# A change to a kernel

A Trainium2 kernel in Tile. Each change is traced through the code before it is run; then its result is given, and at the end why.

## The reference

~~~python
import numpy as np
def setup_inputs():
    B, S, D = 8, 8192, 512
    return {
        "x": np.random.randn(B, S, D).astype(np.float32),
        "lengths": np.random.randint(16, S, size=(B,)).astype(np.int64),
        "w": np.random.randn(D, D).astype(np.float32),
    }
def reference(x, lengths, w):
    B, S, D = x.shape
    pos = np.arange(S)[None, :, None]
    mask = (pos < lengths[:, None, None]).astype(np.float32)
    masked = x * mask
    cs = np.cumsum(masked, axis=1)
    midpoints = (lengths // 2).clip(0)
    b_idx = np.arange(B)
    mid_features = cs[b_idx, midpoints, :]
    return np.matmul(mid_features[:, None, :], w).squeeze(1).astype(np.float32)
import numpy as _np_drawn
_drawn = setup_inputs
def setup_inputs():
    _np_drawn.random.seed(118111574)
    return _drawn()
~~~

## The kernel

This version passes the check below.

~~~python
from contextlib import ExitStack
import concourse.bass as bass
import concourse.tile as tile
from concourse import mybir
from concourse._compat import with_exitstack
F32 = mybir.dt.float32
I32 = mybir.dt.int32
ALU = mybir.AluOpType
ds = bass.ds
P = 128
@with_exitstack
def kernel_body(
    ctx: ExitStack,
    tc: tile.TileContext,
    x: bass.AP,
    lengths: bass.AP,
    w: bass.AP,
    out: bass.AP,
):
    nc = tc.nc
    ctx.enter_context(nc.allow_non_contiguous_dma(reason="lengths"))
    B, S, D = x.shape
    G = 4
    BLK = P * G
    NB = S // 2 // BLK
    KC = D // P
    STEP = 32
    xf = x.rearrange("b s d -> (b s) d")
    lens_words = lengths.tensor.reshape([B]).bitcast(I32).ap().rearrange("(o t) -> o t", o=1)
    ctx.enter_context(tc.tile_critical(no_gpsimd_drain=True))
    def sb(name, shape, dt=F32):
        return ctx.enter_context(nc.sbuf_tensor(name, shape, dt))
    def ps(name, shape):
        return ctx.enter_context(nc.psum_tensor(name, shape, F32))
    def sem(name):
        return tc.alloc_semaphore(name)
    xt = sb("xt", [P, 2, NB, G, D])
    rem = sb("rem", [P, B, G, D])
    wt = sb("wt", [P, KC, D])
    lens = sb("lens", [P, 2 * B], I32)
    cnt = sb("cnt", [P, B], I32)
    cap = sb("cap", [P, B], I32)
    row = sb("row", [P, 1], I32)
    mask = sb("mask", [P, B, B])
    sel = sb("sel", [P, 2 * B - 1])
    zero = sb("zero", [1, D])
    fold_i = sb("fold_i", [P, B], I32)
    fold = sb("fold", [P, B])
    s_sb = sb("s_sb", [P, D])
    mf_sb = sb("mf_sb", [P, KC, B])
    o_sb = sb("o_sb", [P, P])
    s_ps = ps("s_ps", [P, D])
    mf_ps = ps("mf_ps", [P, D])
    o_ps = ps("o_ps", [P, D])
    s_full = [[sem(f"full{b}_{k}") for k in range(NB)] for b in range(B)]
    s_rem = [[sem(f"rem{b}_{k}") for k in range(3)] for b in range(B)]
    s_free = [sem(f"free{b}") for b in range(B)]
    s_w, s_len, s_out = sem("w"), sem("len"), sem("out")
    s_pool, s_dve, s_pe = sem("pool"), sem("dve"), sem("pe")
    def counts(eng):
        regs = [eng.alloc_register(f"n_{eng.engine.name}_{i}") for i in range(2 * B)]
        eng.load(regs, lens_words)
        for b in range(B):
            length, n = regs[2 * b], regs[2 * b + 1]
            eng.reg_alu(n, length, 1, ALU.logical_shift_right)
            eng.reg_alu(n, n, 1, ALU.add)
            eng.reg_alu(n, n, length, ALU.min)
        return regs[1::2], regs[0]
    def whole_blocks(eng, n, body, k=0):
        if k < NB:
            with eng.If_cmp(n, BLK * (k + 1), "IS_GE"):
                body(k)
                whole_blocks(eng, n, body, k + 1)
    DVE_SEL, DVE_MASK = 3, 12
    block = ctx.enter_context(nc.Block(no_gpsimd_drain=True))
    @block.sync
    def _(sp):
        ns, t = counts(sp)
        def wait_free(b, k):
            if b >= 0:
                with sp.If_cmp(ns[b], BLK * (k + 1), "IS_GE"):
                    sp.wait_ge(s_free[b], k + 1)
                with sp.Else():
                    wait_free(b - 2, k)
        for b in range(B):
            def load_block(k):
                wait_free(b - 2, k)
                sp.dma_start(
                    out=xt[:, b % 2, k],
                    in_=x[b, k * BLK:(k + 1) * BLK].rearrange("(p g) d -> p g d", g=G),
                ).then_inc(s_full[b][k], 16)
            whole_blocks(sp, ns[b], load_block)
        def rows(b, first, count):
            return xf[ds(sp.snap(first) + b * S, count)]
        sp.wait_ge(s_pool, 1)
        for b in range(B):
            base = sp.alloc_register(f"base{b}")
            sp.reg_alu(t, ns[b], 256, ALU.bitwise_and)
            with sp.If_cmp(t, 1, "IS_GE"):
                sp.reg_alu(base, ns[b], ~(2 * 256 - 1), ALU.bitwise_and)
                sp.dma_start(
                    out=rem[:, b, 0:2],
                    in_=rows(b, base, 256).rearrange("(p g) d -> p g d", g=2),
                ).then_inc(s_rem[b][0], 16)
            sp.reg_alu(t, ns[b], 128, ALU.bitwise_and)
            with sp.If_cmp(t, 1, "IS_GE"):
                sp.reg_alu(base, ns[b], ~(2 * 128 - 1), ALU.bitwise_and)
                sp.dma_start(out=rem[:, b, 2], in_=rows(b, base, 128)).then_inc(s_rem[b][1], 16)
            sp.reg_alu(t, ns[b], 127, ALU.bitwise_and)
            sp.reg_alu(base, ns[b], ~127, ALU.bitwise_and)
            def load_last(lo, hi):
                if hi - lo == STEP:
                    sp.dma_start(out=rem[:hi, b, 3], in_=rows(b, base, hi)).then_inc(s_rem[b][2], 16)
                    return
                mid = (lo + hi) // 2
                with sp.If_cmp(t, mid, "IS_GT"):
                    load_last(mid, hi)
                with sp.Else():
                    load_last(lo, mid)
            with sp.If_cmp(t, 1, "IS_GE"):
                load_last(0, 128)
        sp.wait_ge(s_dve, DVE_MASK + 3)
        for j in range(0, 4, 2):
            sp.dma_start(out=out[:, j * P:(j + 1) * P], in_=o_sb[32 * j:32 * j + B]).then_inc(s_out, 16)
        sp.wait_ge(s_out, 64)
    @block.scalar
    def _(act):
        act.dma_start(out=lens[:], in_=lens_words.to_broadcast((P, 2 * B))).then_inc(s_len, 16)
        act.dma_start(out=wt[:], in_=w.rearrange("(kc p) d -> p kc d", p=P)).then_inc(s_w, 16)
        act.wait_ge(s_dve, DVE_MASK + 3)
        for j in range(1, 4, 2):
            act.dma_start(out=out[:, j * P:(j + 1) * P], in_=o_sb[32 * j:32 * j + B]).then_inc(s_out, 16)
    @block.gpsimd
    def _(pool):
        pool.memset(rem[:, :, 3], 0.0).then_inc(s_pool, 1)
        pool.iota(row[:], pattern=[[0, 1]], base=0, channel_multiplier=1)
        pool.iota(fold_i[:], pattern=[[-1, B]], base=128, channel_multiplier=1).then_inc(s_pool, 1)
    @block.vector
    def _(dve):
        done = 0
        def step(do, *args, **kw):
            nonlocal done
            if done:
                dve.wait_ge(s_dve, done)
            do(*args, **kw).then_inc(s_dve, 1)
            done += 1
        step(dve.memset, zero[:], 0.0)
        step(dve.memset, sel[:], 0.0)
        step(dve.memset, sel[:, B - 1:B], 1.0)
        assert done == DVE_SEL
        step(dve.memset, mask[:], 0.0)
        step(dve.memset, o_ps[:, :P], 0.0)
        dve.wait_ge(s_len, 16)
        step(dve.tensor_scalar, out=cnt[:], in0=lens[:, ::2], scalar1=1, scalar2=None,
             op0=ALU.logical_shift_right)
        step(dve.tensor_scalar, out=cap[:], in0=cnt[:], scalar1=1, scalar2=None, op0=ALU.add)
        step(dve.tensor_tensor, out=cnt[:], in0=cap[:], in1=lens[:, ::2], op=ALU.min)
        step(dve.tensor_scalar, out=cap[:], in0=cnt[:], scalar1=127, scalar2=None,
             op0=ALU.bitwise_and)
        dve.wait_ge(s_pool, 2)
        step(dve.tensor_tensor, out=mask[:].rearrange("p a b -> p (a b)")[:, ::B + 1], in0=cap[:],
             in1=row[:].to_broadcast((P, B)), op=ALU.is_gt)
        step(dve.tensor_scalar, out=cnt[:], in0=fold_i[:], scalar1=31, scalar2=None,
             op0=ALU.bitwise_and)
        step(dve.tensor_scalar, out=fold[:], in0=cnt[:], scalar1=0, scalar2=None, op0=ALU.is_equal)
        assert done == DVE_MASK
        dve.wait_ge(s_pe, 1)
        step(dve.tensor_copy, out=s_sb[:], in_=s_ps[:])
        dve.wait_ge(s_pe, 2)
        step(dve.tensor_copy, out=mf_sb[:].rearrange("p a b -> p (a b)"), in_=mf_ps[:, :KC * B])
        dve.wait_ge(s_pe, 3)
        step(dve.tensor_copy, out=o_sb[:], in_=o_ps[:, :P])
    @block.tensor
    def _(pe):
        ns, t = counts(pe)
        def add(j, weights, rows):
            return pe.matmul(s_ps[32 * j:32 * j + weights.shape[-1]], lhsT=weights, rhs=rows,
                             start=False, stop=False, skip_group_check=True,
                             tile_position=(0, 32 * j))
        pe.wait_ge(s_dve, DVE_SEL)
        for j in range(4):
            pe.matmul(s_ps[32 * j:32 * j + 32], lhsT=zero[:, :32], rhs=zero[:],
                      start=True, stop=False, skip_group_check=True, tile_position=(0, 32 * j))
        for b in range(B):
            one = sel[:, B - 1 - b:2 * B - 1 - b]
            def add_block(k):
                pe.wait_ge(s_full[b][k], 16)
                for j in range(G):
                    mm = add(j, one, xt[:, b % 2, k, j])
                mm.then_inc(s_free[b], 1)
            whole_blocks(pe, ns[b], add_block)
        pe.wait_ge(s_dve, DVE_MASK)
        for b in range(B):
            one = sel[:, B - 1 - b:2 * B - 1 - b]
            pe.reg_alu(t, ns[b], 256, ALU.bitwise_and)
            with pe.If_cmp(t, 1, "IS_GE"):
                pe.wait_ge(s_rem[b][0], 16)
                for j in range(2):
                    add(j, one, rem[:, b, j])
            pe.reg_alu(t, ns[b], 128, ALU.bitwise_and)
            with pe.If_cmp(t, 1, "IS_GE"):
                pe.wait_ge(s_rem[b][1], 16)
                add(2, one, rem[:, b, 2])
            pe.reg_alu(t, ns[b], 127, ALU.bitwise_and)
            with pe.If_cmp(t, 1, "IS_GE"):
                pe.wait_ge(s_rem[b][2], 16)
                add(3, mask[:, b], rem[:, b, 3])
        for j in range(4):
            mm = pe.matmul(s_ps[32 * j:32 * j + 32], lhsT=zero[:, :32], rhs=zero[:],
                           start=False, stop=True, skip_group_check=True,
                           tile_position=(0, 32 * j))
        mm.then_inc(s_pe, 1)
        pe.wait_ge(s_dve, DVE_MASK + 1)
        for kc in range(KC):
            mm = pe.matmul(mf_ps[:, kc * B:(kc + 1) * B], lhsT=s_sb[:, kc * P:(kc + 1) * P],
                           rhs=fold[:], start=True, stop=True)
        mm.then_inc(s_pe, 1)
        pe.wait_ge(s_dve, DVE_MASK + 2)
        pe.wait_ge(s_w, 16)
        for kc in range(KC):
            for j in range(4):
                mm = pe.matmul(o_ps[32 * j:32 * j + B, :P], lhsT=mf_sb[:, kc],
                               rhs=wt[:, kc, j * P:(j + 1) * P],
                               start=(kc == 0), stop=(kc == KC - 1), tile_position=(0, 32 * j))
        mm.then_inc(s_pe, 1)
_INS = ['x', 'lengths', 'w']
_OUTS = [((8, 512), 'float32')]
def kernel(**inputs):
    import numpy as _np
    import concourse.bacc as _bacc
    import concourse.tile as _tile
    from concourse import mybir as _mybir
    from concourse.bass_utils import run_bass_kernel_spmd as _run
    nc = _bacc.Bacc("TRN2", target_bir_lowering=False, num_devices=1)
    arrays, args = {}, []
    for name in _INS:
        a = _np.ascontiguousarray(inputs[name])
        if a.dtype.kind in "iu":
            a = a.astype(_np.int64)
        arrays[f"in_{name}_dram"] = a
        args.append(nc.dram_tensor(f"in_{name}_dram", a.shape, _mybir.dt.from_np(a.dtype), kind="ExternalInput").ap())
    for i, (shape, dtype) in enumerate(_OUTS):
        dt = _mybir.dt.from_np(_np.dtype(dtype))
        args.append(nc.dram_tensor(f"out_{i}_dram", shape, dt, kind="ExternalOutput").ap())
    with _tile.TileContext(nc) as tc:
        kernel_body(tc, *args)
    r = _run(nc, [arrays], core_ids=[0])
    got = tuple(r.results[0][f"out_{i}_dram"] for i in range(len(_OUTS)))
    return got[0]
~~~

## The check

Each version is built for the chip and then run in the instruction-level simulator with its race detector on. The run must end, and the outputs must be finite and agree with the reference within bounds. A version can fail by a data race, a semaphore race, a deadlock, NaN or inf, wrong values, a read of memory that it has not written, or a refusal by the build. The simulator fills memory that was never written with NaN and refuses most reads of bytes that still belong to an earlier tile. Tile gives a tile its slot at its first write; tiles of one tag take their slots in the order in which the code first writes them, while other ready work may be reordered; a deadlock over slots is found when the kernel is built.

## Change 1, to the kernel above

~~~diff
--- before.py
+++ after.py
@@ -6,7 +6,7 @@
 F32 = mybir.dt.float32
 I32 = mybir.dt.int32
 ALU = mybir.AluOpType
-ds = bass.ds
+AX = mybir.AxisListType
 P = 128
 @with_exitstack
 def kernel_body(
@@ -20,12 +20,19 @@
     nc = tc.nc
     ctx.enter_context(nc.allow_non_contiguous_dma(reason="lengths"))
     B, S, D = x.shape
-    G = 4
-    BLK = P * G
-    NB = S // 2 // BLK
+    U = 4
     KC = D // P
-    STEP = 32
-    xf = x.rearrange("b s d -> (b s) d")
+    R = 8
+    UB = S // U
+    FRONT, BACK = 2, 2
+    R0 = [P * U] * FRONT + [0] * (B - FRONT - BACK) + [P] * BACK
+    MOST = B * (S // 2 // U + 1)
+    C = -(-MOST // P)
+    C1 = 8
+    FAR = 1 << 17
+    K = [1 - r // U for r in R0]
+    JUMP = [UB + (R0[b + 1] - R0[b]) // U - K[b] for b in range(B - 1)] + [FAR]
+    xu = x.rearrange("b (q u) d -> (b q) (u d)", u=U)
     lens_words = lengths.tensor.reshape([B]).bitcast(I32).ap().rearrange("(o t) -> o t", o=1)
     ctx.enter_context(tc.tile_critical(no_gpsimd_drain=True))
     def sb(name, shape, dt=F32):
@@ -34,195 +41,281 @@
         return ctx.enter_context(nc.psum_tensor(name, shape, F32))
     def sem(name):
         return tc.alloc_semaphore(name)
-    xt = sb("xt", [P, 2, NB, G, D])
-    rem = sb("rem", [P, B, G, D])
+    xt = sb("xt", [P, R, U * D])
+    xf = sb("xf", [P, FRONT, U, D])
+    xb = sb("xb", [P, BACK, D])
     wt = sb("wt", [P, KC, D])
-    lens = sb("lens", [P, 2 * B], I32)
-    cnt = sb("cnt", [P, B], I32)
-    cap = sb("cap", [P, B], I32)
-    row = sb("row", [P, 1], I32)
-    mask = sb("mask", [P, B, B])
-    sel = sb("sel", [P, 2 * B - 1])
+    lens = sb("lens", [1, 2 * B], I32)
+    l8 = sb("l8", [1, B], I32)
+    l2 = sb("l2", [1, B], I32)
+    kk = sb("kk", [1, B])
+    negk = sb("negk", [1, B])
+    jump = sb("jump", [1, B])
+    row = sb("row", [1, 5 * B])
+    qk = sb("qk", [1, B])
+    mm_ = sb("mm_", [1, B])
+    total = sb("total", [1, 1], I32)
+    ones = sb("ones", [1, P])
     zero = sb("zero", [1, D])
+    p_i = sb("p_i", [P, 1], I32)
+    rank_i = sb("rank_i", [P, 1], I32)
+    rank_m = sb("rank_m", [P, 1], I32)
+    rank4 = sb("rank4", [P, 1])
+    rank = sb("rank", [P, 1])
+    q_i = sb("q_i", [P, C], I32)
+    v_i = sb("v_i", [P, C * U], I32)
+    f_i = sb("f_i", [P, U], I32)
+    q = sb("q", [P, C])
+    v4 = sb("v4", [P, C * U])
+    z = sb("z", [P, C, B + 1])
+    ge = sb("ge", [P, C, B])
+    idx = sb("idx", [P, C], I32)
+    early = sb("early", [P, C, U, B])
+    wc = sb("wc", [P, C, U, B])
+    wf = sb("wf", [P, FRONT, U, B])
+    wb = sb("wb", [P, BACK, B])
     fold_i = sb("fold_i", [P, B], I32)
+    fold_m = sb("fold_m", [P, B], I32)
     fold = sb("fold", [P, B])
     s_sb = sb("s_sb", [P, D])
     mf_sb = sb("mf_sb", [P, KC, B])
     o_sb = sb("o_sb", [P, P])
     s_ps = ps("s_ps", [P, D])
-    mf_ps = ps("mf_ps", [P, D])
+    mf_ps = [ps(f"mf_ps{k}", [P, D]) for k in range(KC)]
     o_ps = ps("o_ps", [P, D])
-    s_full = [[sem(f"full{b}_{k}") for k in range(NB)] for b in range(B)]
-    s_rem = [[sem(f"rem{b}_{k}") for k in range(3)] for b in range(B)]
-    s_free = [sem(f"free{b}") for b in range(B)]
-    s_w, s_len, s_out = sem("w"), sem("len"), sem("out")
-    s_pool, s_dve, s_pe = sem("pool"), sem("dve"), sem("pe")
-    def counts(eng):
-        regs = [eng.alloc_register(f"n_{eng.engine.name}_{i}") for i in range(2 * B)]
-        eng.load(regs, lens_words)
-        for b in range(B):
-            length, n = regs[2 * b], regs[2 * b + 1]
-            eng.reg_alu(n, length, 1, ALU.logical_shift_right)
-            eng.reg_alu(n, n, 1, ALU.add)
-            eng.reg_alu(n, n, length, ALU.min)
-        return regs[1::2], regs[0]
-    def whole_blocks(eng, n, body, k=0):
-        if k < NB:
-            with eng.If_cmp(n, BLK * (k + 1), "IS_GE"):
-                body(k)
-                whole_blocks(eng, n, body, k + 1)
-    DVE_SEL, DVE_MASK = 3, 12
-    block = ctx.enter_context(nc.Block(no_gpsimd_drain=True))
-    @block.sync
-    def _(sp):
-        ns, t = counts(sp)
-        def wait_free(b, k):
-            if b >= 0:
-                with sp.If_cmp(ns[b], BLK * (k + 1), "IS_GE"):
-                    sp.wait_ge(s_free[b], k + 1)
-                with sp.Else():
-                    wait_free(b - 2, k)
-        for b in range(B):
-            def load_block(k):
-                wait_free(b - 2, k)
-                sp.dma_start(
-                    out=xt[:, b % 2, k],
-                    in_=x[b, k * BLK:(k + 1) * BLK].rearrange("(p g) d -> p g d", g=G),
-                ).then_inc(s_full[b][k], 16)
-            whole_blocks(sp, ns[b], load_block)
-        def rows(b, first, count):
-            return xf[ds(sp.snap(first) + b * S, count)]
-        sp.wait_ge(s_pool, 1)
-        for b in range(B):
-            base = sp.alloc_register(f"base{b}")
-            sp.reg_alu(t, ns[b], 256, ALU.bitwise_and)
-            with sp.If_cmp(t, 1, "IS_GE"):
-                sp.reg_alu(base, ns[b], ~(2 * 256 - 1), ALU.bitwise_and)
-                sp.dma_start(
-                    out=rem[:, b, 0:2],
-                    in_=rows(b, base, 256).rearrange("(p g) d -> p g d", g=2),
-                ).then_inc(s_rem[b][0], 16)
-            sp.reg_alu(t, ns[b], 128, ALU.bitwise_and)
-            with sp.If_cmp(t, 1, "IS_GE"):
-                sp.reg_alu(base, ns[b], ~(2 * 128 - 1), ALU.bitwise_and)
-                sp.dma_start(out=rem[:, b, 2], in_=rows(b, base, 128)).then_inc(s_rem[b][1], 16)
-            sp.reg_alu(t, ns[b], 127, ALU.bitwise_and)
-            sp.reg_alu(base, ns[b], ~127, ALU.bitwise_and)
-            def load_last(lo, hi):
-                if hi - lo == STEP:
-                    sp.dma_start(out=rem[:hi, b, 3], in_=rows(b, base, hi)).then_inc(s_rem[b][2], 16)
-                    return
-                mid = (lo + hi) // 2
-                with sp.If_cmp(t, mid, "IS_GT"):
-                    load_last(mid, hi)
-                with sp.Else():
-                    load_last(lo, mid)
-            with sp.If_cmp(t, 1, "IS_GE"):
-                load_last(0, 128)
-        sp.wait_ge(s_dve, DVE_MASK + 3)
+    bc_ps = ps("bc_ps", [P, D])
+    s_full = [sem(f"full{k}") for k in range(R)]
+    s_front = [sem(f"front{k}") for k in range(FRONT)]
+    s_back = [sem(f"back{k}") for k in range(BACK)]
+    s_w = [sem(f"w{k}") for k in range(KC)]
+    s_len, s_out, s_pool, s_dve, s_pe, s_done, s_zero = (
+        sem(n) for n in ("len", "out", "pool", "dve", "pe", "done", "zero"))
+    def engine_body(eng, name):
+        eng.br(f"{name}_0")
+        return nc.body(f"{name}_0", valid_engines=[eng.engine])
+    END = "gather_end"
+    bodies = {}
+    def sync(sp):
+        sp.dma_start(out=xf[:, 0], in_=x[0, :P * U].rearrange("(p u) d -> p u d", u=U)).then_inc(
+            s_front[0], 16)
+        sp.dma_start(out=xf[:, 1], in_=x[1, :P * U].rearrange("(p u) d -> p u d", u=U)).then_inc(
+            s_front[1], 16)
+        sp.wait_ge(s_dve, marks["out"])
         for j in range(0, 4, 2):
             sp.dma_start(out=out[:, j * P:(j + 1) * P], in_=o_sb[32 * j:32 * j + B]).then_inc(s_out, 16)
         sp.wait_ge(s_out, 64)
-    @block.scalar
-    def _(act):
-        act.dma_start(out=lens[:], in_=lens_words.to_broadcast((P, 2 * B))).then_inc(s_len, 16)
-        act.dma_start(out=wt[:], in_=w.rearrange("(kc p) d -> p kc d", p=P)).then_inc(s_w, 16)
-        act.wait_ge(s_dve, DVE_MASK + 3)
+    def scalar(act):
+        act.dma_start(out=lens[:], in_=lens_words).then_inc(s_len, 16)
+        for k in range(R):
+            act.memzero(xt[:, k]).then_inc(s_zero, 1)
+        act.wait_ge(s_dve, marks["out"])
         for j in range(1, 4, 2):
             act.dma_start(out=out[:, j * P:(j + 1) * P], in_=o_sb[32 * j:32 * j + B]).then_inc(s_out, 16)
-    @block.gpsimd
-    def _(pool):
-        pool.memset(rem[:, :, 3], 0.0).then_inc(s_pool, 1)
-        pool.iota(row[:], pattern=[[0, 1]], base=0, channel_multiplier=1)
+    def gpsimd(pool):
+        pool.iota(rank_i[:], pattern=[[0, 1]], base=0, channel_multiplier=13)
+        pool.iota(q_i[:], pattern=[[P, C]], base=0, channel_multiplier=0)
+        pool.iota(p_i[:], pattern=[[0, 1]], base=0, channel_multiplier=1)
+        pool.iota(v_i[:], pattern=[[P * U, C], [1, U]], base=U, channel_multiplier=0)
+        pool.iota(f_i[:], pattern=[[1, U]], base=0, channel_multiplier=U)
         pool.iota(fold_i[:], pattern=[[-1, B]], base=128, channel_multiplier=1).then_inc(s_pool, 1)
-    @block.vector
-    def _(dve):
-        done = 0
+        def gather(c):
+            if c < R:
+                pool.wait_ge(s_zero, c + 1)
+            else:
+                pool.wait_ge(s_done, c - R + 1)
+            pool.indirect_dma_start(
+                out=xt[:, c % R], out_offset=None, in_=xu,
+                in_offset=bass.IndirectOffsetOnAxis(ap=idx[:, c:c + 1], axis=0),
+                bounds_check=B * UB - 1, oob_is_err=False,
+            ).then_inc(s_full[c % R], 16)
+        n = pool.alloc_register("n_pool")
+        pool.wait_ge(s_dve, marks["idx0"])
+        gather(0)
+        pool.load(n, total[:])
+        pool.wait_ge(s_dve, marks["idx"])
+        pool.br("gp_1")
+        with nc.body("gp_tail", valid_engines=[pool.engine]):
+            for k in range(BACK):
+                pool.dma_start(out=xb[:, k], in_=x[B - BACK + k, :P]).then_inc(s_back[k], 16)
+            for k in range(KC):
+                pool.dma_start(out=wt[:, k], in_=w[k * P:(k + 1) * P]).then_inc(s_w[k], 16)
+            pool.br(END)
+        for c in range(1, C):
+            with nc.body(f"gp_{c}", valid_engines=[pool.engine]):
+                pool.br_cmp(n, P * c, f"gp_go{c}", "gp_tail", "IS_GT")
+            with nc.body(f"gp_go{c}", valid_engines=[pool.engine]):
+                gather(c)
+                pool.br(f"gp_{c + 1}" if c + 1 < C else "gp_tail")
+    marks = {}
+    done = [0]
+    def vector(dve):
         def step(do, *args, **kw):
-            nonlocal done
-            if done:
-                dve.wait_ge(s_dve, done)
+            if done[0]:
+                dve.wait_ge(s_dve, done[0])
             do(*args, **kw).then_inc(s_dve, 1)
-            done += 1
+            done[0] += 1
+        def mark(name):
+            marks[name] = done[0]
+        tt = dve.tensor_tensor
+        ts = dve.tensor_scalar
+        def runs(values):
+            k = 0
+            while k < len(values):
+                e = k
+                while e < len(values) and values[e] == values[k]:
+                    e += 1
+                yield k, e, values[k]
+                k = e
         step(dve.memset, zero[:], 0.0)
-        step(dve.memset, sel[:], 0.0)
-        step(dve.memset, sel[:, B - 1:B], 1.0)
-        assert done == DVE_SEL
-        step(dve.memset, mask[:], 0.0)
-        step(dve.memset, o_ps[:, :P], 0.0)
+        step(dve.memset, ones[:], 1.0)
+        mark("ones")
+        for t, values in ((negk, [-a for a in K]), (kk, K), (jump, JUMP)):
+            for k, e, value in runs(values):
+                step(dve.memset, t[:, k:e], float(value))
+        dve.wait_ge(s_pool, 1)
+        step(ts, out=rank_m[:], in0=rank_i[:], scalar1=P - 1, scalar2=None, op0=ALU.bitwise_and)
+        step(ts, out=rank[:], in0=rank_m[:], scalar1=0.0, scalar2=None, op0=ALU.add)
+        step(ts, out=rank4[:], in0=rank_m[:], scalar1=float(U), scalar2=None, op0=ALU.mult)
+        step(ts, out=q[:], in0=q_i[:], scalar1=rank[:], scalar2=None, op0=ALU.add)
+        step(ts, out=z[:, :, B], in0=q[:], scalar1=float(R0[0] // U), scalar2=None, op0=ALU.add)
         dve.wait_ge(s_len, 16)
-        step(dve.tensor_scalar, out=cnt[:], in0=lens[:, ::2], scalar1=1, scalar2=None,
-             op0=ALU.logical_shift_right)
-        step(dve.tensor_scalar, out=cap[:], in0=cnt[:], scalar1=1, scalar2=None, op0=ALU.add)
-        step(dve.tensor_tensor, out=cnt[:], in0=cap[:], in1=lens[:, ::2], op=ALU.min)
-        step(dve.tensor_scalar, out=cap[:], in0=cnt[:], scalar1=127, scalar2=None,
-             op0=ALU.bitwise_and)
-        dve.wait_ge(s_pool, 2)
-        step(dve.tensor_tensor, out=mask[:].rearrange("p a b -> p (a b)")[:, ::B + 1], in0=cap[:],
-             in1=row[:].to_broadcast((P, B)), op=ALU.is_gt)
-        step(dve.tensor_scalar, out=cnt[:], in0=fold_i[:], scalar1=31, scalar2=None,
-             op0=ALU.bitwise_and)
-        step(dve.tensor_scalar, out=fold[:], in0=cnt[:], scalar1=0, scalar2=None, op0=ALU.is_equal)
-        assert done == DVE_MASK
+        step(ts, out=l8[:], in0=lens[:, ::2], scalar1=3, scalar2=None, op0=ALU.logical_shift_right)
+        step(tt, out=mm_[:], in0=l8[:], in1=negk[:], op=ALU.max)
+        step(dve.tensor_tensor_scan, out=row[:, :B], data0=kk[:], data1=mm_[:], initial=0.0,
+             op0=ALU.add, op1=ALU.add)
+        step(tt, out=row[:, B:2 * B], in0=jump[:], in1=mm_[:], op=ALU.subtract)
+        mark("row")
+        step(ts, out=total[:], in0=row[:, B - 1:B], scalar1=0.0, scalar2=None, op0=ALU.add)
+        step(tt, out=qk[:], in0=row[:, :B], in1=mm_[:], op=ALU.subtract)
         dve.wait_ge(s_pe, 1)
-        step(dve.tensor_copy, out=s_sb[:], in_=s_ps[:])
+        def table(a, e):
+            n = e - a
+            step(tt, out=ge[:, a:e], in0=q[:, a:e].unsqueeze(2).to_broadcast((P, n, B)),
+                 in1=bc_ps[:, :B].unsqueeze(1).to_broadcast((P, n, B)), op=ALU.is_ge)
+            step(tt, out=z[:, a:e, :B], in0=ge[:, a:e],
+                 in1=bc_ps[:, B:2 * B].unsqueeze(1).to_broadcast((P, n, B)), op=ALU.mult)
+            step(dve.tensor_reduce, out=idx[:, a:e], in_=z[:, a:e], axis=AX.X, op=ALU.add)
+        table(0, C1)
+        mark("idx0")
+        step(ts, out=l2[:], in0=lens[:, ::2], scalar1=1, scalar2=None, op0=ALU.logical_shift_right)
+        step(dve.scalar_tensor_tensor, out=row[:, 2 * B:3 * B], in0=l2[:], scalar=1.0,
+             in1=lens[:, ::2], op0=ALU.add, op1=ALU.min)
+        step(tt, out=row[:, 3 * B:4 * B], in0=qk[:], in1=negk[:], op=ALU.add)
+        step(dve.scalar_tensor_tensor, out=row[:, 4 * B:], in0=qk[:], scalar=float(U),
+             in1=row[:, 2 * B:3 * B], op0=ALU.mult, op1=ALU.add)
+        mark("row2")
+        table(C1, C)
+        mark("idx")
+        step(dve.memset, wf[:], 0.0)
+        step(dve.memset, wb[:], 0.0)
         dve.wait_ge(s_pe, 2)
-        step(dve.tensor_copy, out=mf_sb[:].rearrange("p a b -> p (a b)"), in_=mf_ps[:, :KC * B])
+        for b in range(FRONT):
+            step(tt, out=wf[:, b, :, b], in0=f_i[:],
+                 in1=bc_ps[:, 2 * B + b:2 * B + b + 1].to_broadcast((P, U)), op=ALU.is_lt)
+        mark("front")
+        def weights(a, e):
+            n = e - a
+            step(tt, out=ge[:, a:e], in0=q[:, a:e].unsqueeze(2).to_broadcast((P, n, B)),
+                 in1=bc_ps[:, 3 * B:4 * B].unsqueeze(1).to_broadcast((P, n, B)), op=ALU.is_ge)
+            step(tt, out=early[:, a:e].rearrange("p c u b -> p (c u) b"),
+                 in0=v4[:, a * U:e * U].unsqueeze(2).to_broadcast((P, n * U, B)),
+                 in1=bc_ps[:, 4 * B:5 * B].unsqueeze(1).to_broadcast((P, n * U, B)), op=ALU.is_lt)
+            step(tt, out=wc[:, a:e], in0=early[:, a:e],
+                 in1=ge[:, a:e].unsqueeze(2).to_broadcast((P, n, U, B)), op=ALU.mult)
+        step(ts, out=v4[:], in0=v_i[:], scalar1=rank4[:], scalar2=None, op0=ALU.add)
+        weights(0, C1)
+        mark("w0")
+        weights(C1, C)
+        step(tt, out=wb[:].rearrange("p s b -> p (s b)")[:, B - BACK::B + 1],
+             in0=p_i[:].to_broadcast((P, BACK)), in1=bc_ps[:, 3 * B - BACK:3 * B], op=ALU.is_lt)
+        step(ts, out=fold_m[:], in0=fold_i[:], scalar1=31, scalar2=None, op0=ALU.bitwise_and)
+        step(ts, out=fold[:], in0=fold_m[:], scalar1=0, scalar2=None, op0=ALU.is_equal)
+        mark("w")
         dve.wait_ge(s_pe, 3)
+        for k in range(KC):
+            step(dve.tensor_copy, out=s_sb[:, k * P:(k + 1) * P], in_=s_ps[:, k * P:(k + 1) * P])
+        mark("s")
+        for k in range(KC):
+            dve.wait_ge(s_pe, 4 + k)
+            step(dve.tensor_copy, out=mf_sb[:, k], in_=mf_ps[k][:, :B])
+        mark("mf")
+        dve.wait_ge(s_pe, 4 + KC)
         step(dve.tensor_copy, out=o_sb[:], in_=o_ps[:, :P])
-    @block.tensor
-    def _(pe):
-        ns, t = counts(pe)
-        def add(j, weights, rows):
-            return pe.matmul(s_ps[32 * j:32 * j + weights.shape[-1]], lhsT=weights, rhs=rows,
+        mark("out")
+    def tensor(pe):
+        def add(j, weights, rows, cols=slice(0, D)):
+            return pe.matmul(s_ps[32 * j:32 * j + B, cols], lhsT=weights, rhs=rows,
                              start=False, stop=False, skip_group_check=True,
                              tile_position=(0, 32 * j))
-        pe.wait_ge(s_dve, DVE_SEL)
+        n = pe.alloc_register("n_pe")
+        pe.wait_ge(s_dve, marks["ones"])
         for j in range(4):
             pe.matmul(s_ps[32 * j:32 * j + 32], lhsT=zero[:, :32], rhs=zero[:],
                       start=True, stop=False, skip_group_check=True, tile_position=(0, 32 * j))
-        for b in range(B):
-            one = sel[:, B - 1 - b:2 * B - 1 - b]
-            def add_block(k):
-                pe.wait_ge(s_full[b][k], 16)
-                for j in range(G):
-                    mm = add(j, one, xt[:, b % 2, k, j])
-                mm.then_inc(s_free[b], 1)
-            whole_blocks(pe, ns[b], add_block)
-        pe.wait_ge(s_dve, DVE_MASK)
-        for b in range(B):
-            one = sel[:, B - 1 - b:2 * B - 1 - b]
-            pe.reg_alu(t, ns[b], 256, ALU.bitwise_and)
-            with pe.If_cmp(t, 1, "IS_GE"):
-                pe.wait_ge(s_rem[b][0], 16)
-                for j in range(2):
-                    add(j, one, rem[:, b, j])
-            pe.reg_alu(t, ns[b], 128, ALU.bitwise_and)
-            with pe.If_cmp(t, 1, "IS_GE"):
-                pe.wait_ge(s_rem[b][1], 16)
-                add(2, one, rem[:, b, 2])
-            pe.reg_alu(t, ns[b], 127, ALU.bitwise_and)
-            with pe.If_cmp(t, 1, "IS_GE"):
-                pe.wait_ge(s_rem[b][2], 16)
-                add(3, mask[:, b], rem[:, b, 3])
         for j in range(4):
-            mm = pe.matmul(s_ps[32 * j:32 * j + 32], lhsT=zero[:, :32], rhs=zero[:],
-                           start=False, stop=True, skip_group_check=True,
-                           tile_position=(0, 32 * j))
-        mm.then_inc(s_pe, 1)
-        pe.wait_ge(s_dve, DVE_MASK + 1)
-        for kc in range(KC):
-            mm = pe.matmul(mf_ps[:, kc * B:(kc + 1) * B], lhsT=s_sb[:, kc * P:(kc + 1) * P],
-                           rhs=fold[:], start=True, stop=True)
-        mm.then_inc(s_pe, 1)
-        pe.wait_ge(s_dve, DVE_MASK + 2)
-        pe.wait_ge(s_w, 16)
-        for kc in range(KC):
-            for j in range(4):
-                mm = pe.matmul(o_ps[32 * j:32 * j + B, :P], lhsT=mf_sb[:, kc],
-                               rhs=wt[:, kc, j * P:(j + 1) * P],
-                               start=(kc == 0), stop=(kc == KC - 1), tile_position=(0, 32 * j))
-        mm.then_inc(s_pe, 1)
+            mm = pe.matmul(o_ps[32 * j:32 * j + 32, :P], lhsT=zero[:, :32], rhs=zero[:, :P],
+                           start=True, stop=False, skip_group_check=True, tile_position=(0, 32 * j))
+        pe.wait_ge(s_dve, marks["row"])
+        pe.matmul(bc_ps[:, :2 * B], lhsT=ones[:], rhs=row[:, :2 * B], start=True, stop=True,
+                  ).then_inc(s_pe, 1)
+        pe.wait_ge(s_dve, marks["row2"])
+        pe.load(n, total[:])
+        pe.matmul(bc_ps[:, 2 * B:5 * B], lhsT=ones[:], rhs=row[:, 2 * B:], start=True, stop=True,
+                  skip_group_check=True).then_inc(s_pe, 1)
+        pe.wait_ge(s_dve, marks["front"])
+        for b in range(FRONT):
+            pe.wait_ge(s_front[b], 16)
+            for u in range(U):
+                add(u, wf[:, b, u], xf[:, b, u])
+        def chunk(c):
+            pe.wait_ge(s_full[c % R], 16 * (c // R + 1))
+            for u in range(U):
+                mm = add(u, wc[:, c, u], xt[:, c % R, u * D:(u + 1) * D])
+            mm.then_inc(s_done, 1)
+        pe.wait_ge(s_dve, marks["w0"])
+        chunk(0)
+        pe.br("pe_1")
+        with nc.body("pe_tail", valid_engines=[pe.engine]):
+            hint = pe.mark_branch_hint_location()
+            pe.wait_ge(s_dve, marks["w"])
+            for k in range(BACK):
+                pe.wait_ge(s_back[k], 16)
+                for j in range(4):
+                    cols = slice(j * P, (j + 1) * P)
+                    mm = add(j, wb[:, k], xb[:, k, cols], cols)
+            mm.then_inc(s_pe, 1)
+            for k in range(KC):
+                pe.wait_ge(s_dve, marks["s"] - KC + k + 1)
+                pe.matmul(mf_ps[k][:, :B], lhsT=s_sb[:, k * P:(k + 1) * P], rhs=fold[:],
+                          start=True, stop=True).then_inc(s_pe, 1)
+            for k in range(KC):
+                pe.wait_ge(s_dve, marks["mf"] - KC + k + 1)
+                pe.wait_ge(s_w[k], 16)
+                for j in range(4):
+                    mm = pe.matmul(o_ps[32 * j:32 * j + B, :P], lhsT=mf_sb[:, k],
+                                   rhs=wt[:, k, j * P:(j + 1) * P], start=False,
+                                   stop=(k == KC - 1), skip_group_check=True,
+                                   tile_position=(0, 32 * j))
+            mm.then_inc(s_pe, 1)
+            pe.br(END).branch_hint(hint)
+        for c in range(1, C):
+            with nc.body(f"pe_{c}", valid_engines=[pe.engine]):
+                if c == C1:
+                    pe.wait_ge(s_dve, marks["w"])
+                pe.br_cmp(n, P * c, f"pe_go{c}", "pe_tail", "IS_GT")
+            with nc.body(f"pe_go{c}", valid_engines=[pe.engine]):
+                chunk(c)
+                pe.br(f"pe_{c + 1}" if c + 1 < C else "pe_tail")
+    programs = [(nc.vector, vector, "dv"), (nc.sync, sync, "sy"), (nc.scalar, scalar, "ac"),
+                (nc.gpsimd, gpsimd, "gp"), (nc.tensor, tensor, "pe")]
+    for eng, _, name in programs:
+        eng.br(f"{name}_0")
+    for eng, program, name in programs:
+        with nc.body(f"{name}_0", valid_engines=[eng.engine]):
+            program(eng)
+            if name not in ("gp", "pe"):
+                eng.br(END)
+    nc.switch_bb(END)
 _INS = ['x', 'lengths', 'w']
 _OUTS = [((8, 512), 'float32')]
 def kernel(**inputs):
~~~

### Trace

1. Hunks in order.
- `ds` is replaced by `AX`.
- Constants: U=4, R=8, UB=2048, R0=[512,512,0,0,0,0,128,128], MOST=8200, C=65, C1=8, K=[-127,-127,1,1,1,1,-31,-31], `JUMP`, and the view `xu` [16384, 2048].
- SBUF: ring `xt` [P,8,2048], `xf`, `xb`, one-partition rows, and the tables `q`, `z`, `ge`, `idx`, `early`, `wc`, `wf`, `wb`.
- PSUM: `mf_ps` becomes four tensors and `bc_ps` is new.
- Semaphores: `s_full[8]`, `s_front`, `s_back`, `s_w[4]`, `s_done`, `s_zero`.
- SP loads `xf` and stores `out`. ACT loads `lens`, zeroes `xt` and stores `out`.
- Pool runs six iotas, indirect gathers into the ring, then loads `xb` and `wt`.
- DVE builds indices and weights from `bc_ps`, then evacuates PSUM.
- PE broadcasts `row` into `bc_ps` with two matmuls, accumulates front, chunks and back, folds, and multiplies by `wt`.
- The closing `stop=True` matmuls, the `o_ps` memset, `s_free`, `s_rem` and `nc.Block` go; bodies and branches replace them.

2. Space. `xt` 64 KiB, `xf` 16, `xb` 4, `wt` 8, `early` and `wc` 8320 bytes each, the rest near 15 KiB: about 125 KiB of roughly 208. PSUM tensors are [128,512] fp32, one bank each: 1+4+1+1 = 7 of 8. Both fit.

3. Index arithmetic. With m = len>>3, the unit holding the midpoint row, `mm_` = max(m, -K) and the count per batch is `mm_`+K = m+1-R0/4, floored at 0. The scan gives running totals Q[b]. The offset step from b to b+1 must be UB + ΔR0/4 - (mm+K), which is `jump - mm_`. Take len0=2000, len1=600: counts 123 and 0, Q=[123,123]. q=0 gives idx 128 (row 512 of batch 0); q=122 gives 250. q=123 passes both thresholds: 123+128+(2175-250)+(2047-127) = 4096, unit 0 of batch 2. Past the total, FAR lifts idx over `bounds_check` 16383. Values stay under 2^24, so the fp32 sums are exact.

4. Weights. `row[3B:4B]` = Q[b]-mm-K = Q[b-1]. `row[4B:]` = 4Q[b-1]+4-R0+n, and `v4` = 4q+u+4, so `is_lt` means 4(q-Q[b-1])+u+R0 < n, the row number against n. Units of later batches map to a row ≥ 4(m+1) > midpoint, giving weight 0. `wb` flat indices 6 and 15 are (s=0,b=6) and (s=1,b=7), against columns 22:24. `rank` = 13p mod 128 is a permutation since 13 is odd. The sums agree with the reference.

5. First writes. Could a skipped gather row carry NaN into the matmul? Gather c<8 has `pool.wait_ge(s_zero, c + 1)` after `act.memzero(xt[:, k])`, so skipped rows are zero or finite old data under weight 0. `wf` and `wb` are memset whole. `z[:, :, B]` is written before `table`. `s_ps` and `o_ps[:, :P]` get `start=True` zero matmuls on all four quadrants, which also replaces the removed memset. `total` is written after `row`; Pool loads it after `idx0`, PE after `row2`, both later marks.

6. Ring. Gather 0 raises `s_full[0]` to 16; chunk 0 waits for 16 and raises `s_done` to 1. Gather 8 waits `s_done`≥1, then brings `s_full[0]` to 32, and chunk 8 waits for 16·2. Gather 64 waits `s_done`≥57, slot 0, value 144 = 16·9. Only one DMA per `s_full` semaphore is in flight. `s_done` rides on the last matmul, and the Trainium skill ("TensorE: Matmul & The Clock Gate") states that matmuls start and end in program order. Both engines branch on the same `total`, so the trip counts match.

7. Weight readiness. Chunks 0-7 follow `marks["w0"]`; `pe_8` and `pe_tail` wait `marks["w"]`. Gathers from 1 on follow `marks["idx"]`. While gather 0 reads `idx[:, 0:1]`, DVE writes `idx[:, 8:65]`, other SBUF bytes. No overlap there.

8. `s_pe` counts: 1 and 2 for the broadcasts, 3 after the back matmuls, 4-7 for `mf_ps[k]`, 8 for `o_ps`. DVE waits 1, 2, 3, 4+k and `4 + KC` = 8. `s_out` gets four increments of 16. Cycles: `idx0` needs `s_pe` 1, which needs `row`; `front` needs 2, which needs `row2`. Every wait can be met.

9. Tail banks. DVE copies `s_ps` piece k+1 while PE writes `mf_ps[k]`, and copies `mf_ps[k]` while PE writes `mf_ps[k+1]` or `o_ps`: separate banks each time. The last `s_ps` write precedes `s_pe` 3. Hardware permits a synchronised read of an unclosed group; whether the builder objects to the missing `stop` is not in the printed lines.

10. `bc_ps`. First write: `pe.matmul(bc_ps[:, :2 * B], ...)`, guarded for DVE by `dve.wait_ge(s_pe, 1)`. Second write: `pe.wait_ge(s_dve, marks["row2"])`, `pe.load`, then `pe.matmul(bc_ps[:, 2 * B:5 * B], ...)`, 128 partitions, columns 16:40. `table(0, C1)` finishes before `row2`, so it is ordered ahead of this write. What does DVE do after `mark("row2")`? It runs `table(C1, C)`, reading `bc_ps[:, :B]` and `bc_ps[:, B:2 * B]` on 128 partitions. Those steps wait only on `s_dve`. `dve.wait_ge(s_pe, 2)` stands after `mark("idx")` and two memsets, and PE does not wait for `idx`. The same increment releases both engines, and each read streams 57×8 = 456 elements per partition, long enough to overlap the matmul. The columns are disjoint (0:16 against 16:40), and `start=True` clears bits, not data. The Trainium skill ("PSUM — Partial Sum Buffer") states that a TensorE write and a VectorE read in one bank and quadrant collide even at disjoint columns, and that guarding goes by bank. The code sits in `tile_critical` with hand-written semaphores, so nothing is inserted. This pair is unordered on every input.

11. Later `bc_ps` reads (`wf`, `weights`, `wb`) follow `s_pe` 2, and PE never writes that bank again.

12. Operand legality. Each DVE instruction takes at most one PSUM input; Pool and the DMAs touch no PSUM; the gather is issued from Pool; two-input SBUF operands start at partition 0. `tensor_reduce` adds into the int32 `idx`; whether the builder's accumulation check accepts that, the Trainium skill does not say. The same holds for `memzero` and the body and branch calls.

13. Weighing. Values, first writes, ring and counts close. A build refusal over the int32 reduction would come first but rests on nothing printed. The pair in step 10 is unordered on every schedule and comes early, before any chunk. It escapes only if the detector compares bytes rather than banks, in which case the version would likely pass. The forecast is a PSUM bank conflict on `bc_ps` between the second broadcast matmul and `table(C1, C)`.

Verdict before the run: it fails with a data race (chance of passing: 30 in 100).

### Result

The version was refused by the build.

~~~text
ValueError: Not accumulating in float32! This might be a precision bug. Fix or silence `with nc.allow_low_precision(reason=...):`
  line 315, in kernel_body: program(eng)
  line 198, in vector: table(0, C1)
  line 197, in table: step(dve.tensor_reduce, out=idx[:, a:e], in_=z[:, a:e], axis=AX.X, op=ALU.add)
  line 155, in step: do(*args, **kw).then_inc(s_dve, 1)
~~~

## Trying a fix

Step 12 left open whether `tensor_reduce` may add into the int32 `idx`; the message refuses it at `table(0, C1)`: "Not accumulating in float32!". A repair must sum into float32, then convert into `idx`, kept int32 for the gather's offsets. Inside `table` this mends both calls.

~~~diff
--- before.py
+++ after.py
@@ -70,4 +70,5 @@
     z = sb("z", [P, C, B + 1])
     ge = sb("ge", [P, C, B])
+    idx_f = sb("idx_f", [P, C])
     idx = sb("idx", [P, C], I32)
     early = sb("early", [P, C, U, B])
@@ -195,5 +196,6 @@
             step(tt, out=z[:, a:e, :B], in0=ge[:, a:e],
                  in1=bc_ps[:, B:2 * B].unsqueeze(1).to_broadcast((P, n, B)), op=ALU.mult)
-            step(dve.tensor_reduce, out=idx[:, a:e], in_=z[:, a:e], axis=AX.X, op=ALU.add)
+            step(dve.tensor_reduce, out=idx_f[:, a:e], in_=z[:, a:e], axis=AX.X, op=ALU.add)
+            step(dve.tensor_copy, out=idx[:, a:e], in_=idx_f[:, a:e])
         table(0, C1)
         mark("idx0")
~~~

The sum now lands in float32, and its whole values below 2^24 convert exactly. `step` waits between the two instructions, and the marks count the added step, so later waits follow. `idx_f` takes 260 bytes per partition. The hidden risk is step 10: the second broadcast into `bc_ps` is unordered against `table(C1, C)` in one bank, on disjoint columns. A detector that compares banks would refuse it; one that compares bytes would pass it. Chance of passing: 62 in 100.

The patched version failed with a data race.

~~~text
PsumBankConflict: PSUM bank conflict (core 0): PE WRITE(bc_ps) and the earlier DVE READ(bc_ps) both use PSUM bank 6, partitions 0-31, and nothing orders them: the earlier instruction is DVE instruction #32 and engine PE is only synchronized with DVE instructions through #31. Two engines may not access one 2048-byte PSUM bank within the same 32-partition quadrant at the same time, reads included and whether or not their bytes overlap (here partitions 0-127 on DVE and 0-127 on PE): the bank is one single-ported RAM per partition and the hardware does not arbitrate. On trn2 the NEFF runs to completion and NRT reports TRAINIUM_NC_ERROR_TYPE_PSUM_COLLISION (NRT_EXEC_COMPLETED_WITH_ERR, code 1004), a colliding read can return corrupted data and a colliding Activation or DVE write is mostly dropped; measured for every pairing of a PE write, an Activation read or write and a DVE read or write in one block, clean across quadrants and across banks. Order the two with a semaphore wait, or put them on different banks. (neuron-cc's scheduler fences such pairs, in a pass concourse does not run; Ti
~~~

### A second try, on top of the first

The int32 refusal is gone; the race it hid, found in step 10, now shows. PE's write and DVE read #32 both use `bc_ps` in bank 6; the message is cut after its advice. With the added copy, `marks["row2"]` is 31, so #32 is the `is_ge` of `table(C1, C)`, and #33, its `mult`, reads the bank too. Change 1 set this off by letting PE write `bc_ps[:, 2 * B:5 * B]` after `marks["row2"]`. A repair must order that write after both reads or move it to another bank. Waiting for `marks["idx"]`, 35, does the first in one line and covers `row2`; a second tensor would touch every later read and take the eighth bank. Elsewhere `s_ps`, `mf_ps` and `o_ps` are read only after their last writes.

~~~diff
--- before.py
+++ after.py
@@ -261,5 +261,5 @@
         pe.matmul(bc_ps[:, :2 * B], lhsT=ones[:], rhs=row[:, :2 * B], start=True, stop=True,
                   ).then_inc(s_pe, 1)
-        pe.wait_ge(s_dve, marks["row2"])
+        pe.wait_ge(s_dve, marks["idx"])
         pe.load(n, total[:])
         pe.matmul(bc_ps[:, 2 * B:5 * B], lhsT=ones[:], rhs=row[:, 2 * B:], start=True, stop=True,
~~~

PE now passes only after step 35, so reads #32 and #33 are complete before the second broadcast, and `row` and `total` are still ready. No cycle arises: DVE reaches 35 needing only `s_pe` 1, and its wait for 2 comes later. Later reads of `bc_ps` follow that count. What remains is a fault behind this one, such as the unclosed groups in `s_ps` or the branch bodies, and it weighs little. Chance of passing: 85 in 100.

The patched version passed the check.

The run confirms both repairs together, in simulation; the patched version was not run on a chip. The float32 sum cures the refusal, and the wait closes the bank conflict but orders more than needed: the last `bc_ps` read before it is step 33, while PE waits for 35. It gives up PE's overlap with `table(C1, C)`, where a separate bank would keep it. "needing only `s_pe` 1" is false: DVE also waits for `s_pool` and `s_len`, though neither depends on PE. The first try's "A repair must sum into float32" is too strong: the message also offers an `allow_low_precision` context. The second try's "must order that write after both reads or move it" leaves out a third repair: DVE could wait for `s_pe` 2 before `table(C1, C)`, which orders both reads after the write.

## Why change 1 failed

The deciding rule comes from the first message: outside an `allow_low_precision` context, the builder refuses this add reduction because its output is not float32. The failing version's other running sum, `tensor_tensor_scan`, writes the fp32 `row`; the kernel before the change has no such reduction.

The hidden fault has the rule that step 10 takes from the Trainium skill: order by bank. Before the change DVE read each PSUM tensor only after the `s_pe` count that followed PE's last write there.

On a chip. The build refuses this version, so no program exists and nothing reaches a chip.

The trace in hindsight. Step 12 stood on the right line: "`tensor_reduce` adds into the int32 `idx`". Step 13 then set it aside: a refusal "would come first but rests on nothing printed". That was true only of the rule, which first appears in the message; the ranking and the forecast of a data race for this version were wrong. The output's dtype and `op=ALU.add` are printed, so the doubt could have carried more weight.

Step 10 holds: once the refusal was mended, the next run reported exactly its pair. Its argument from overlap in time was not needed, since the missing wait decides it. Step 13's escape, a detector that compares bytes, is ruled out by that run. The missing `stop` that step 9 left open and the calls that step 12 left open passed in the patched version.

To carry over. When a change adds a `tensor_reduce` with add, read the dtype of its `out` tile: an int32 output with no `allow_low_precision` context open is refused at build time even when the sums are exact. That refusal comes before any race report, wherever the race stands in the code, since the race detector runs only after the build.
